# Forward pass with attention, recurrent, MLP, spatial-gating and linear-attention blocks

A Trainium2 kernel in Tile, and a series of changes to it. Each change is traced through the code, then its result is given.

The kernel streams its weights as a fixed list of units: `emit_raw` loads all but the first on the sync queue into three `raw` buffers, and `emit_hl` splits each half into an F32R high part and low part on the Scalar and Vector engines. `use` hands out the units in that list order, and `xstat` and `wstat` multiply the split weights with split activations on the Tensor engine, with tokens or features on the output partitions. PSUM is divided into four `acc` banks and four `mp` banks, and most evictions go to tagged SBUF slots. Most transposes that follow an eviction are kept in `later` and emitted by `flush`, while background generators advance inside `use`. The framework derives all semaphores from tile accesses, and `after` adds issue-order edges on top.

## The inputs

The reference program's inputs, by name, type and shape:

~~~text
x: float32 [1, 256, 1024]
meta_tokens: float32 [16, 1024]
w_in: float32 [1, 1024, 6144]
w_na_out: float32 [1, 512, 1024]
w_hg_out: float32 [1, 512, 1024]
w_o: float32 [1, 1024, 1024]
w_up: float32 [1, 1024, 4096]
w_down: float32 [1, 4096, 1024]
norm_mix: float32 [1, 1024]
norm_mlp: float32 [1, 1024]
norm_final: float32 [1024]
hg_norm: float32 [1, 512]
na_rpb: float32 [1, 8, 15, 31]
hg_lb_logits: float32 [2, 2, 512]
c_2: float32 [1, 1024]
ada_w_2: float32 [2, 1024, 3072]
ada_b_2: float32 [2, 3072]
norm_g_2: float32 [2, 1024]
even_in_w_2: float32 [1, 1024, 5120]
pool_w_2: float32 [1, 4, 256, 256]
pool_scale_2: float32 [1, 1024]
sgu_norm_g_2: float32 [1, 1024]
sgu_w_2: float32 [1, 8, 128, 128]
sgu_b_2: float32 [1, 8, 128]
even_out_w_2: float32 [1, 2048, 1024]
odd_in_w_2: float32 [1, 1024, 7184]
gla_gate_w_2: float32 [1, 16, 512]
gla_gate_b_2: float32 [1, 512]
gla_norm_g_2: float32 [1, 4, 256]
odd_out_w_2: float32 [1, 2048, 1024]
final_g_2: float32 [1024]
~~~

## The kernel

This version passes the check below. Parts that the changes do not touch are left out, as marked.

~~~python
from contextlib import ExitStack, contextmanager
import concourse.bass as bass
import concourse.tile as tile
from concourse import mybir
from concourse._compat import with_exitstack
F32 = mybir.dt.float32
F32R = mybir.dt.float32r
BF16 = mybir.dt.bfloat16
U8 = mybir.dt.uint8
AF = mybir.ActivationFunctionType
ALU = mybir.AluOpType
AX = mybir.AxisListType
D = 1024
EPS = 1e-6
NRAW, NHL, TA, TB, QD = 3, 6, 3, 6, 3
LOW, URGENT, HP, HB = 400, 300, 100, 16
LAG = 16
TF, P1, P2, P3 = 5, 4, 6, 8
B1, B3, B4, L2, L3 = 2925, 2500, 2500, 1200, 1500
C_LV = 0
C_ID = 896
C_WIN = C_ID + 128
C_GLA = C_WIN + 80
C_CUM = C_GLA + 128
C_RC = C_CUM + 128
C_N = C_RC + 64
R_C, R_MIX, R_MLP, R_FIN, R_NG, R_LB, R_ADA, R_SGB = 0, 8, 16, 24, 32, 48, 64, 112
def consts():
    import numpy as np
    c = np.zeros((128, C_N), np.float32)
    p = np.arange(128)
    c[:, C_ID:C_ID + 128] = np.eye(128)
    for i in range(7):
        a, b = p[:, None] >> i, p[None, :] >> i
        c[:, 128 * i:128 * i + 128] = (a ^ b) == 1
    for hf in (0, 1):
        col = 32 * hf + 31 - p % 32
        key = 24 * hf + np.arange(40)
        s = np.clip(col - 8, 0, 48)
        ok = (key[None, :] >= s[:, None]) & (key[None, :] < s[:, None] + 16)
        c[:, C_WIN + 40 * hf:C_WIN + 40 * hf + 40] = np.where(ok, 0.0, -1e30)
    t = np.arange(128)
    c[:, C_GLA:C_GLA + 128] = p[:, None] <= t[None, :]
    c[:, C_CUM:C_CUM + 128] = ((p[:, None] <= t[None, :]) & (p[:, None] // 64 == t[None, :] // 64)) / 16.0
    for g, w in enumerate((2, 4, 8, 16)):
        c[:, C_RC + 16 * g:C_RC + 16 * g + 16] = 1.0 / np.minimum(np.arange(16) + 1, w)
    return c
@with_exitstack
def kernel_body(
    ctx: ExitStack,
    tc: tile.TileContext,
    x, meta, w_in, w_na_out, w_hg_out, w_o, w_up, w_down, hg_norm, na_rpb,
    ada_w, ada_b, even_in_w, pool_w, pool_scale, sgu_norm_g, sgu_w, even_out_w,
    odd_in_w, gla_gate_w, gla_gate_b, gla_norm_g, odd_out_w, final_g, norm_final,
    vecs, cst, out, dbg=None,
):
    nc = tc.nc
    V, S, T, G = nc.vector, nc.scalar, nc.tensor, nc.gpsimd
    dbg = dbg or {}
    cp = ctx.enter_context(tc.tile_pool(name="cp", bufs=1))
    rawp = ctx.enter_context(tc.tile_pool(name="rawp", bufs=NRAW))
    hlp = ctx.enter_context(tc.tile_pool(name="hlp", bufs=NHL))
    slot = ctx.enter_context(tc.tile_pool(name="slot", bufs=1))
    tmp = ctx.enter_context(tc.tile_pool(name="tmp", bufs=2))
    accp = ctx.enter_context(tc.tile_pool(name="accp", bufs=4, space=bass.MemoryType.PSUM))
    mp = ctx.enter_context(tc.tile_pool(name="mp", bufs=4, space=bass.MemoryType.PSUM))
    uid = [0]
    def nm(s):
        uid[0] += 1
        return f"{s}_{uid[0]}"
    def mt(i, shape, dt=F32, name="m"):
        return slot.tile(shape, dt, name=nm(name), tag=f"m{i}")
    def lt(i, shape, dt=F32, name="l"):
        return slot.tile(shape, dt, name=nm(name), tag=f"l{i}")
    def ta(p=128, n=512, dt=F32):
        return tmp.tile([p, n], dt, name=nm("ta"), tag="ta", bufs=TA)
    def tb(p=128, n=512, dt=F32):
        return tmp.tile([p, n], dt, name=nm("tb"), tag="tb", bufs=TB)
    def acc():
        return accp.tile([128, 512], F32, name=nm("acc"), tag="acc")
    def mps():
        return mp.tile([128, 512], F32, name=nm("mp"), tag="mp")
    def small(shape, bufs=8, dt=F32):
        n = 1
        for k in shape[1:]:
            n *= k
        return tmp.tile(shape, dt, name=nm("sm"), tag=f"sm{n}", bufs=bufs)
    def f(ap):
        return ap.bitcast(F32)
    def dump(name, ap):
        if name in dbg:
            nc.sync.dma_start(out=dbg[name], in_=ap)
    ident = cp.tile([128, 128], F32, name="ident")
    cs = cp.tile([128, C_N - C_WIN], F32, name="cs")
    lvl = cp.tile([128, 896], U8, name="lvl")
    vrow = cp.tile([128, 128], F32, name="vrow")
    vc = cp.tile([128, 128], F32, name="vc")
    h = [cp.tile([128, D], F32, name=f"h{t}") for t in range(2)]
    def C(o, n):
        return cs[:, o - C_WIN:o - C_WIN + n]
    ones_r = cp.tile([128, 128], F32R, name="ones_r")
    V.memset(f(ones_r), 1.0)
    zero1 = cp.tile([128, 1], F32, name="zero1")
    G.memset(zero1, 0.0)
    mhalf = cp.tile([128, 8], F32, name="mhalf")
# ... lines 106 to 108 left out
    def add_units(key, w, k0, c0):
        units.append((key, w[k0:k0 + 512, c0:c0 + 512].rearrange("(k p) n -> p k n", p=128)))
# ... lines 111 to 121 left out
    def add_up(j):
        for k in range(2):
            add_units(("up", j, k), w_up, 512 * k, 512 * j)
    def add_down(j):
        for n in range(2):
            add_units(("dn", j, n), w_down, 512 * j, 512 * n)
# ... lines 128 to 132 left out
    EV = [("v0", 2048), ("v1", 2560), ("a0", 0), ("a1", 512), ("u0", 1024), ("u1", 1536)]
# ... lines 134 to 143 left out
    OD = [("sv0", 4112), ("sq0", 2064), ("sk0", 3088), ("sv1", 4624), ("sq1", 2576), ("sk1", 3600),
          ("gq", 0), ("gk", 512), ("gv0", 1024), ("gv1", 1536)]
    for n, c0 in OD:
        for k in range(2):
            add_units((n, k), odd_in_w, 512 * k, c0)
    for j in (2, 3, 0, 1):
        for k in range(2):
            add_units(("og", j, k), odd_in_w, 512 * k, 5136 + 512 * j)
    for j in (2, 3, 0, 1):
        for n in range(2):
            add_units(("oo", j, n), odd_out_w, 512 * j, 512 * n)
    raw_t, hl_t = {}, {}
    borrowed = {}
    cap = [1 << 30]
    BORROW = {("v0", 0): (("m8", "m9"), ("m10", "m11")), ("v0", 1): (("l0", "l1"), ("l2", "m18")),
              ("wo", 1, 1): (("m7", "m12"), ("m13", "m14")),
              ("up", 0, 0): (("m15", "m16"), ("m17", "m18")), ("up", 0, 1): (("l0", "m4"), ("m5", "m6")),
              ("sv0", 0): (("m15", "l1"), ("m18", "l2")), ("sv0", 1): (("m4", "m5"), ("m10", "m11"))}
    st = {"raw": 0, "hl": 0, "use": 0, "grp": 0}
    def emit_raw(n):
        while st["raw"] < min(n, len(units)):
            i = st["raw"]
            t = rawp.tile([128, 2048], F32, name=nm("raw"), tag="raw")
            src = units[i][1]
            d = t.rearrange("p (k n) -> p k n", n=src.shape[2])
            for k in (slice(0, 2), slice(2, 4)) if i < QD else (slice(None),):
                nc.sync.dma_start(out=d[:, k], in_=src[:, k])
            raw_t[i] = t
            st["raw"] += 1
    for key, tags in BORROW.items():
        i = [u[0] for u in units].index(key)
        for k, g in enumerate(tags):
            borrowed[2 * i + k] = g
    @contextmanager
    def capped(key):
        cap[0] = 2 * [u[0] for u in units].index(key)
        yield
        cap[0] = 1 << 30
    def emit_hl(i0):
        while st["hl"] < min(2 * len(units), cap[0]):
            i = st["hl"]
            if i not in borrowed and sum(k not in borrowed for k in range(i0, i)) >= NHL:
                break
            emit_raw(i // 2 + 1)
            r = raw_t[i // 2][:, 1024 * (i % 2):1024 * (i % 2) + 1024]
            if i in borrowed:
                hi, lo = (slot.tile([128, 2, 512], F32R, name=nm("wb"), tag=g) for g in borrowed[i])
            else:
                hi = hlp.tile([128, 2, 512], F32R, name=nm("whi"), tag="whi")
                lo = hlp.tile([128, 2, 512], F32R, name=nm("wlo"), tag="wlo")
            S.activation(out=hi.rearrange("p k n -> p (k n)"), in_=r, func=AF.Copy)
            V.tensor_tensor(out=lo.rearrange("p k n -> p (k n)"), in0=r,
                            in1=f(hi.rearrange("p k n -> p (k n)")), op=ALU.subtract)
            hl_t[i] = (hi, lo)
            st["hl"] += 1
    later = []
    def flush(n=None):
        for _ in range(len(later) if n is None else n):
            with urgent():
                later.pop(0)()
# ... lines 204 to 207 left out
    last_t, last_mm = [], []
    def after(instructions):
        es = ExitStack()
        for ins in instructions:
            es.enter_context(tc.issue_after(ins.ins))
        return es
    @contextmanager
    def flushed(n):
        last_t.clear()
        flush(n)
        with after(last_t):
            yield
    def urgent():
        return tc.high_priority(offset=URGENT)
# ... lines 222 to 240 left out
    beside = []
    def group():
        st["grp"] += 1
        es, n = ExitStack(), 0
        while n < len(beside) and beside[n][0] <= st["grp"] - LAG:
            n += 1
        if n:
            es.enter_context(tc.issue_after(beside[n - 1][1]))
            del beside[:n]
        return es
    def bg_drain(low=False):
        while bg or low and lbg:
            bg_step(1e9, 1e9 if low else 0)
    def use(key, budget=None):
        i = st["use"]
        assert units[i][0] == key, (units[i][0], key)
        with after(behind):
            emit_hl(2 * i)
        behind.clear()
        emit_raw(max(i, st["hl"] // 2 - NHL // 2) + NRAW)
        st["use"] += 1
        bg_step(budget or base[0], base[1])
        q = [hl_t.pop(2 * i), hl_t.pop(2 * i + 1)]
        return [(q[k // 2][0][:, k % 2], q[k // 2][1][:, k % 2]) for k in range(4)]
    def xstat(ps, xs, ws, first, last):
        n = len(xs)
        for k in range(n):
# ... lines 268 to 270 left out
            last_mm[:] = [T.matmul(ps, lhsT=xl, rhs=wh, start=False, stop=last and k == n - 1)]
    def wstat(ps, xs, ws, b, first, last):
        n = len(xs)
        for k in range(n):
            (xh, xl), (wh, wl) = xs[k], ws[k]
            c = slice(128 * b, 128 * b + 128)
            T.matmul(ps, lhsT=wh[:, c], rhs=xh, start=first and k == 0, stop=False)
            T.matmul(ps, lhsT=wh[:, c], rhs=xl, start=False, stop=False)
            T.matmul(ps, lhsT=wl[:, c], rhs=xh, start=False, stop=last and k == n - 1)
    def wstat_unit(name, xT, n, evict, budget=None):
        w0 = use((name, 0), budget)
        nl = len(later)
# ... lines 283 to 289 left out
        for b in range(4):
            with group():
                wstat(ps[b][:, 0:n], xs[4:8], w1, b, False, True)
            evict(b, ps[b][:, 0:n])
    def tok(xT, k, t):
        hh, ll = xT[k // 4]
        return hh[:, k % 4, 128 * t:128 * t + 128], ll[:, k % 4, 128 * t:128 * t + 128]
    def xstat_unit(keys, xT, evict, budget=None, tfirst=False, ps=None):
        ps = ps or [acc(), acc()]
        if tfirst:
            ws = use(keys[0], budget) + use(keys[1], budget)
            for t in range(2):
                nl = len(later)
                xs = [tok(xT, k, t) for k in range(8)]
                xstat(ps[t], xs[:TF], ws[:TF], True, False)
                with flushed(nl):
                    xstat(ps[t], xs[TF:], ws[TF:], False, True)
                evict(t, ps[t])
        else:
            for i in range(2):
                ws = use(keys[i], budget)
                nl = len(later)
                for t in range(2):
                    with group():
                        xstat(ps[t], [tok(xT, 4 * i + k, t) for k in range(4)], ws, i == 0, i == 1)
                    if i == 1:
                        evict(t, ps[t])
                flush(nl)
    def transposes(src, n=4):
        ps = mps()
        for b in range(n):
            last_t[:] = [T.transpose(out=ps[:, 128 * b:128 * b + 128], in_=src[:, 128 * b:128 * b + 128],
                                     identity=ident)]
        return ps
    def split_bank(ps, hi, lo, scale=None):
        if scale is None:
            return (S.activation(out=hi, in_=ps, func=AF.Copy),
                    V.tensor_tensor(out=lo, in0=ps, in1=f(hi), op=ALU.subtract))
        else:
            S.activation(out=hi, in_=ps, func=AF.Copy, scale=scale)
            V.scalar_tensor_tensor(out=lo, in0=ps, scalar=scale, in1=f(hi), op0=ALU.mult, op1=ALU.subtract)
    def rstd_of(ms, cols=1, halve=False):
# ... lines 332 to 334 left out
        return r
    def rpow(parts):
        p = parts.shape[0]
        tot, r = small([p, 1], bufs=8), small([p, 1], bufs=8)
        V.tensor_reduce(out=tot, in_=parts, axis=AX.X, op=ALU.add)
        G.tensor_tensor(out=r, in0=tot, in1=mhalf[0:p, 0:1], op=ALU.pow)
        return r
    def sq_mean(src, accum=None, of=None):
        n = src.shape[1]
        j = tmp.tile([128, 1024], BF16, name=nm("junk"), tag="junk", bufs=1)
        a = small([src.shape[0], 1], bufs=8) if accum is None else accum
        S.activation(out=j[0:src.shape[0], 0:n], in_=src, func=AF.Square, scale=float(of or n) ** -0.5, accum_out=a)
        return a
    gr = {}
    cols = cp.tile([128, 2, 16], F32, name="cols")
    csil = cp.tile([128, 8], F32, name="csil")
    def ada(l, js, slots):
        if 4 in js:
            gr[l] = mt(13 + l, [128, D], name="gr")
        parts = [(j, k2) for j in js for k2 in range(4)]
        ws = []
        def load(i):
            if i < len(parts):
                j, k2 = parts[i]
                w = slot.tile([128, 2, 512], F32, name=nm("adw"), tag=slots[i % len(slots)])
                nc.gpsimd.dma_start(out=w, in_=ada_w[l, 256 * k2:256 * k2 + 256, 512 * j:512 * j + 512]
                                    .rearrange("(k p) n -> p k n", p=128))
                ws.append(w)
        for i in range(len(slots)):
            load(i)
        i = len(slots)
        yield 3000
        for j in js:
            a = tb()
            G.memset(a, 0.0)
            nc.gpsimd.dma_start(out=a[0:1], in_=ada_b[l:l + 1, 512 * j:512 * j + 512])
            for k2 in range(4):
                w = ws.pop(0)
                for k in range(2):
                    kk = 2 * k2 + k
                    V.scalar_tensor_tensor(out=a, in0=w[:, k], scalar=csil[:, kk:kk + 1], in1=a,
                                           op0=ALU.mult, op1=ALU.add)
                load(i)
                i += 1
# ... lines 379 to 402 left out
    one_row = cp.tile([1, 128], F32, name="one_row")
# ... lines 404 to 407 left out
    w0 = rawp.tile([128, 2048], F32, name="raw0", tag="raw")
    w0v = w0.rearrange("p (k n) -> p k n", n=512)
    nc.sync.dma_start(out=w0v[:, 0:2], in_=units[0][1][:, 0:2])
    nc.sync.dma_start(out=h[1], in_=x[128:256])
    nc.sync.dma_start(out=w0v[:, 2:4], in_=units[0][1][:, 2:4])
    raw_t[0] = w0
    st["raw"] = 1
    emit_raw(2)
    hm = mt(4, [16, D], name="hm")
    nc.sync.dma_start(out=hm, in_=meta)
    nc.sync.dma_start(out=vrow, in_=vecs)
    emit_raw(NRAW)
    xT = [(mt(0, [128, 4, 272], F32R, "xh0"), mt(1, [128, 4, 272], F32R, "xl0")),
          (mt(2, [128, 4, 272], F32R, "xh1"), mt(3, [128, 4, 272], F32R, "xl1"))]
    xn = [mt(5, [128, D], name="xn0"), mt(6, [128, D], name="xn1"), mt(7, [16, D], name="xnm")]
    def norm_in(t, src, parts):
        p = src.shape[0]
        q = small([p, 3])
        G.memset(q, EPS)
        for i in range(parts):
            n = D // parts
            sq_mean(src[:, n * i:n * i + n], q[:, i:i + 1], D)
        r = rpow(q[:, 0:parts + 1])
        for i in range(2):
            c = slice(512 * i, 512 * i + 512)
            V.scalar_tensor_tensor(out=xn[t][:, c], in0=src[:, c], scalar=r, in1=g_ps[i][0:p],
                                   op0=ALU.mult, op1=ALU.mult)
    def split_in(t, g):
        ps = transposes(xn[t][:, 512 * g:512 * g + 512]).rearrange("p (k t) -> p k t", k=4)
        c = slice(128 * t, 128 * t + 128)
        split_bank(ps, xT[g][0][:, :, c], xT[g][1][:, :, c])
    def first_split(n):
        cap[0] = n
        emit_hl(0)
        cap[0] = 1 << 30
    norm_in(0, h[0], 2)
    first_split(1)
    split_in(0, 0)
    first_split(2)
    norm_in(1, h[1], 1)
    split_in(1, 0)
    first_split(3)
# ... lines 450 to 452 left out
    def meta_in():
        norm_in(2, hm, 1)
        ps = mps()
        for k in range(8):
            T.transpose(out=ps[:, 16 * k:16 * k + 16], in_=xn[2][:, 128 * k:128 * k + 128], identity=ident[0:16, 0:16])
        pv_ = ps[:, 0:128].rearrange("p (k t) -> p k t", k=8)
        for g in range(2):
            split_bank(pv_[:, 4 * g:4 * g + 4], xT[g][0][:, :, 256:272], xT[g][1][:, :, 256:272])
    gg = mt(6, [128, 2, 512], name="gg")
    hgn_b = slot.tile([128, 512], F32, name="hgn_b", tag="c0")
    nc.sync.dma_start(out=hgn_b, in_=hg_norm.to_broadcast([128, 512]))
    def ev_gh(t, ps):
        S.activation(out=gg[:, t], in_=ps, func=AF.Tanh, scale=0.5)
        V.scalar_tensor_tensor(out=gg[:, t], in0=gg[:, t], scalar=1.0, in1=ps, op0=ALU.add, op1=ALU.mult)
        V.tensor_tensor(out=gg[:, t], in0=gg[:, t], in1=hgn_b, op=ALU.mult)
    xstat_unit([("gh", 0), ("gh", 1)], xT, ev_gh)
    meta_in()
    nc.sync.dma_start(out=cs, in_=cst[:, C_WIN:])
    lvf = mt(8, [128, 896], name="lvf")
    nc.sync.dma_start(out=lvf, in_=cst[:, 0:896])
    G.tensor_copy(out=lvl, in_=lvf)
    pv = mps()
    T.transpose(out=pv[:, 0:128], in_=vrow, identity=ident)
    V.tensor_copy(out=vc, in_=pv[:, 0:128])
    lbd = small([128, 8])
    V.tensor_tensor(out=lbd.rearrange("p (d h) -> p d h", d=2),
                    in0=vc[:, R_LB:R_LB + 16].rearrange("p (d l h) -> p d l h", d=2, l=2)[:, :, 0],
                    in1=vc[:, R_LB:R_LB + 16].rearrange("p (d l h) -> p d l h", d=2, l=2)[:, :, 1], op=ALU.subtract)
    fc = cp.tile([128, 4, 8], F32, name="fc")
    lbt = small([128, 8])
    S.activation(out=lbt, in_=lbd, func=AF.Tanh, scale=0.5)
    for o, m, a in ((0, -0.25, 0.25), (1, 0.25, 0.75), (2, 0.125, -0.125), (3, -0.125, 0.125)):
        V.tensor_scalar(out=fc[:, o], in0=lbt, scalar1=m, scalar2=a, op0=ALU.mult, op1=ALU.add)
    S.activation(out=csil, in_=vc[:, R_C:R_C + 8], func=AF.Tanh, scale=0.5)
    V.tensor_scalar(out=csil, in0=csil, scalar1=0.5, scalar2=0.5, op0=ALU.mult, op1=ALU.add)
    V.tensor_tensor(out=csil, in0=csil, in1=vc[:, R_C:R_C + 8], op=ALU.mult)
    KEYS = (((0, 4, 0), 160), ((3, 1, 0), (0, 3, 56), 40))
    bias = [lt(hf, [128, 8, 176], name=f"bias{hf}") for hf in range(2)]
    def bias_loads():
        for hf in range(2):
            raw = mt(10 + hf, [128, 8, 133], name="braw")
            for r in range(4):
                src = bass.AP(tensor=na_rpb.tensor, offset=na_rpb.offset + (7 - r) * 31 - 16 - 8 * hf,
                              ap=[[1, 32], [465, 8], [1, 133]])
                nc.sync.dma_start(out=raw[32 * r:32 * r + 32], in_=src)
            for hd in range(8):
                rv = raw[:, hd]
                for r0, n, o in KEYS[hd // 2 % 2][:-1]:
                    rows = bass.AP(tensor=rv.tensor, offset=rv.offset + 31 * r0, ap=[list(rv.ap[0]), [31, n], [1, 40]])
                    G.tensor_tensor(out=bias[hf][:, hd, o:o + 40 * n].rearrange("p (j c) -> p j c", j=n), in0=rows,
                                    in1=C(C_WIN + 40 * hf, 40).unsqueeze(1).to_broadcast([128, n, 40]), op=ALU.add)
                o = KEYS[hd // 2 % 2][-1]
                G.memset(bias[hf][:, hd, o:o + 16], 0.0)
            yield 0
    kT = lt(2, [128, 4, 2, 176], name="kT")
    NAV = {}
    def grid(ps):
        return bass.AP(tensor=ps.tensor, offset=ps.offset, ap=[list(ps.ap[0]), [24, 2], [64, 4], [1, 40]])
    def to_keys(dst, ps, eng, runs):
        for r0, n, o in runs[:-1]:
# ... lines 513 to 521 left out
    def ev_kn(b, ps):
        to_keys(kT[:, b], ps, b % 2, KEYS[b % 2])
# ... lines 524 to 635 left out
    def ev_z(fd, kd, d):
        def ev(b, ps):
            i = 4 * d + b
            col = lambda o: fc[:, o, i:i + 1]
            S.activation(out=kd[:, b], in_=ps, func=AF.Tanh, scale=0.5)
            S.activation(out=fd[:, b], in_=kd[:, b], func=AF.Identity, scale=col(0), bias=col(1))
            V.tensor_scalar(out=kd[:, b], in0=kd[:, b], scalar1=col(2), scalar2=col(3), op0=ALU.mult, op1=ALU.add)
        return ev
    def ev_q(b, ps):
        q = qq[b // 2][:, 1, b % 2]
        S.activation(out=q, in_=ps, func=AF.Tanh, scale=0.5)
        V.scalar_tensor_tensor(out=q, in0=q, scalar=1.0, in1=ps, op0=ALU.add, op1=ALU.mult)
# ... lines 648 to 652 left out
    vhm = cp.tile([128, 512], F32, name="vhm")
    G.memset(vhm, 0.0)
    hg = {}
    def hgrn():
# ... lines 657 to 677 left out
        def halves(X, n, half):
            return X[:, :, 0:n * 2 * b].rearrange("p h (n two b) -> p h n two b", two=2, b=b)[:, :, :, half, :]
# ... lines 680 to 695 left out
        def chain(b):
            return tc.high_priority(offset=HP if b >= HB else 0)
        pairs = [slice(0, 2), slice(2, 4)]
        keys(1, slice(0, 4))
        while b <= 128:
# ... lines 701 to 724 left out
            Tbv = Tb[:, :, 0:2 * nb2].rearrange("p h (n two) -> p h n two", two=2)
            def up(X, n, half, Tv):
                o = halves(X, n, half)
                nh = X.shape[1]
                if b == 1:
                    V.tensor_tensor(out=o[..., 0], in0=o[..., 0], in1=Tv, op=ALU.mult)
                elif n == 1:
                    V.tensor_tensor(out=o[:, :, 0], in0=o[:, :, 0], in1=Tv.to_broadcast([128, nh, b]), op=ALU.mult)
                else:
                    V.tensor_tensor(out=o, in0=o, in1=Tv.unsqueeze(3).to_broadcast([128, nh, n, b]), op=ALU.mult)
# ... lines 735 to 816 left out
    def ev_gate(n, j):
        def ev(t, ps):
            if j == 0:
                gates[n, t] = (lt(1 + t, [128, D], name="ga") if n == "ga" else mt(16 + t, [128, D], name="gn"))
            S.activation(out=gates[n, t][:, 512 * j:512 * j + 512], in_=ps, func=AF.Tanh, scale=0.5)
# ... lines 822 to 848 left out
            def tail(t=t, n=n, c=c):
                p2 = transposes(mix[t][:, c]).rearrange("p (k t) -> p k t", k=4)
                split_bank(p2, mT[n][0][:, :, 128 * t:128 * t + 128], mT[n][1][:, :, 128 * t:128 * t + 128], 0.5)
            later.append(tail)
        flush(nl)
    dump("mix0", mix[0])
    def out_proj(key, js, xTs, evict, budget=None, ps=None, drain=False, at=8, halves=False):
        first = ps is None
        ps = ps or {(t, n): acc() for n in range(2) for t in range(2)}
        piece = {k: [(p, 0, 512)] for k, p in ps.items()}
        if halves:
            piece[1, 1] = [(ps[1, 1][:, 0:256], 0, 256), (mps()[:, 0:256], 256, 512)]
        seq = [(j, n) for j in js for n in range(2)]
        for j, n in seq[:-3]:
            w = use((key, j, n), budget)
            nl = len(later)
            for t in range(2):
                for p, a, b in piece[t, n]:
                    xstat(p, [tok(xTs[j], k, t) for k in range(4)], cut(w, a, b), first and j == js[0], False)
            flush(nl)
        if drain:
            bg_drain(True)
        ws = [(j, n, use((key, j, n), budget)) for j, n in seq[-3:]]
        for t in range(2):
            nl = len(later)
            for i, (j, n, w) in enumerate(ws):
                xs = [tok(xTs[j], k, t) for k in range(4)]
                st_, sp = first and j == js[0], j == js[-1]
                k = min(max(at - 4 * i, 0), 4) if t else 4
                for p, a, b in piece[t, n]:
                    wc = cut(w, a, b)
                    if k:
                        with after(last_mm if t or i else ()):
                            xstat(p, xs[:k], wc[:k], st_, sp and k == 4)
                    if k < 4:
                        with flushed(nl) if 4 * i <= at else after(last_mm):
                            xstat(p, xs[k:], wc[k:], st_ and not k, sp)
                    if sp:
                        evict(t, n, p, a, b)
    def cut(w, a, b):
        return [(wh[:, a:b], wl[:, a:b]) for wh, wl in w]
    def mod_T(l, t, src, dst):
        with urgent():
            for g in range(2):
                p2 = transposes(src[:, 512 * g:512 * g + 512])
                m = ta()
                for k in range(4):
                    kk = 4 * g + k
                    o, i = m[:, 128 * k:128 * k + 128], p2[:, 128 * k:128 * k + 128]
                    sc, sf = cols[:, l, kk:kk + 1], cols[:, l, 8 + kk:9 + kk]
                    if k % 2:
                        V.tensor_scalar(out=o, in0=i, scalar1=sc, scalar2=sf, op0=ALU.mult, op1=ALU.add)
                    else:
                        S.activation(out=o, in_=i, func=AF.Identity, scale=sc, bias=sf)
                c = slice(128 * t, 128 * t + 128)
                mod_last[:] = split_bank(m.rearrange("p (k t) -> p k t", k=4), dst[g][0][:, :, c], dst[g][1][:, :, c])
    x2T = [(mt(8, [128, 4, 256], F32R, "uh0"), mt(9, [128, 4, 256], F32R, "ul0")),
           (mt(10, [128, 4, 256], F32R, "uh1"), mt(11, [128, 4, 256], F32R, "ul1"))]
    rml = [None, None]
    sqs = [cp.tile([128, 4], F32, name=f"sqs{t}") for t in range(2)]
    for t in range(2):
        G.memset(sqs[t], 0.0)
        G.memset(sqs[t][:, 3:4], EPS)
    def ev_wo(t, n, ps, a, b):
        c = slice(512 * n, 512 * n + 512)
        with urgent():
            V.tensor_tensor(out=h[t][:, c], in0=ps, in1=h[t][:, c], op=ALU.add)
        def tail():
            with urgent():
                p2 = transposes(h[t][:, c])
                hh, ll = x2T[n]
                for k in range(4):
                    o = (slice(None), k, slice(128 * t, 128 * t + 128))
                    pk = p2[:, 128 * k:128 * k + 128]
                    g = vc[:, R_MLP + 4 * n + k:R_MLP + 4 * n + k + 1]
                    mod_last[:] = [
                        S.activation(out=hh[o], in_=pk, func=AF.Copy, scale=g),
                        V.scalar_tensor_tensor(out=ll[o], in0=pk, scalar=g, in1=f(hh[o]), op0=ALU.mult, op1=ALU.subtract)]
        later.append(tail)
        sq_mean(h[t][:, c], sqs[t][:, n:n + 1], D)
        if n == 1:
            rml[t] = rpow(sqs[t])
    with capped(("up", 1, 0)):
        out_proj("wo", range(2), {0: mT[0:1], 1: mT[1:2]}, ev_wo, at=P1)
    dump("h1", h[0])
    base[1] = L2
    def up(j):
        ps = [mps(), mps()]
        hT = mt(4 + 2 * (j % 2), [128, 4, 256], F32R, "hh"), mt(5 + 2 * (j % 2), [128, 4, 256], F32R, "hl")
        def ev(t, p):
            r = ta()
            S.activation(out=r, in_=p, func=AF.Relu, scale=rml[t])
            S.activation(out=r, in_=r, func=AF.Square)
            def tail():
                p2 = transposes(r).rearrange("p (k t) -> p k t", k=4)
                c = slice(128 * t, 128 * t + 128)
                split_bank(p2, hT[0][:, :, c], hT[1][:, :, c])
            later.append(tail)
        xstat_unit([("up", j, 0), ("up", j, 1)], x2T, ev, tfirst=j == 0, ps=ps)
        return [hT]
    dps = {}
    def down(j, hT):
        if j == 0:
            for n in range(2):
                for t in range(2):
                    dps[t, n] = acc()
        for n in range(2):
            w = use(("dn", j, n))
            nl = len(later)
            for t in range(2):
                xstat(dps[t, n], [tok(hT, k, t) for k in range(4)], w, j == 0, False)
            flush(nl)
    ada_slots = ["m15", "m16", "m17", "m18"]
    with capped(("up", 1, 0)):
        hTs = {0: up(0)}
    behind.extend(mod_last)
    lbg.append(ada(0, range(6), ada_slots))
    lbg.append(ada(1, (0, 1), ada_slots))
    for j in range(1, 8):
        hTs[j] = up(j)
        if j < 7:
            down(j - 1, hTs.pop(j - 1))
    nf_b = mt(12, [128, D], name="nf_b")
    nc.sync.dma_start(out=nf_b, in_=norm_final.to_broadcast([128, D]))
    hT0 = [(mt(0, [128, 4, 256], F32R, "eh0"), mt(1, [128, 4, 256], F32R, "el0")),
           (mt(2, [128, 4, 256], F32R, "eh1"), mt(3, [128, 4, 256], F32R, "el1"))]
    x1r = [None, None]
    def ev_dn(t, n, ps, a, b):
        c = slice(512 * n, 512 * n + 512)
        if n == 0:
            q = sqd[t] = small([128, 5], bufs=2)
            G.memset(q[:, 4:5], EPS * EPS)
        q = sqd[t]
        with urgent():
            u = ta()
            V.tensor_tensor(out=u, in0=ps, in1=h[t][:, c], op=ALU.add)
            V.tensor_tensor(out=h[t][:, c], in0=u, in1=nf_b[:, c], op=ALU.mult)
            sq_mean(u, q[:, n:n + 1], D / EPS)
            sq_mean(h[t][:, c], q[:, 2 + n:3 + n], D)
            if n == 1:
                r = rpow(q)
                xn = mt((14, 4)[t], [128, D], name="xn")
                for i in range(2):
                    c = slice(512 * i, 512 * i + 512)
                    V.tensor_scalar(out=xn[:, c], in0=h[t][:, c], scalar1=r, scalar2=None, op0=ALU.mult)
                later.append(lambda: mod_T(0, t, xn, hT0))
        if n == 1:
            s1 = small([128, 1], bufs=8)
            V.tensor_reduce(out=s1, in_=q[:, 0:2], axis=AX.X, op=ALU.add)
            x1r[t] = cp.tile([128, 1], F32, name=f"x1r{t}")
            G.tensor_scalar(out=x1r[t], in0=s1, scalar1=1.0 / EPS, scalar2=EPS, op0=ALU.mult, op1=ALU.add)
            G.tensor_tensor(out=x1r[t], in0=x1r[t], in1=mhalf[:, 0:1], op=ALU.pow)
    sqd = {}
# ... lines 1002 to 1019 left out
    def ev_v(j):
        def ev(t, ps):
            c = slice(512 * j, 512 * j + 512)
            sq_mean(ps, ssv[:, 2 * t + j:2 * t + j + 1], D)
            vv = vn[t].rearrange("p h d -> p (h d)")
            V.tensor_tensor(out=vv[:, c], in0=ps, in1=sg_b[:, c], op=ALU.mult)
            if j == 1:
                s = small([128, 1], bufs=8)
                V.tensor_tensor(out=s, in0=ssv[:, 2 * t:2 * t + 1], in1=ssv[:, 2 * t + 1:2 * t + 2], op=ALU.add)
                r = rstd_of(s)
                S.activation(out=vv, in_=vv, func=AF.Copy, scale=r)
# ... lines 1031 to 1045 left out
    def ev_a(j):
        def ev(b, ps):
            S.activation(out=aT[j][:, b, 16:272], in_=ps, func=AF.Copy)
        return ev
# ... lines 1050 to 1056 left out
        def sh(o, i, d):
            V.tensor_tensor(out=o[..., 16:272], in0=i[..., 16:272], in1=i[..., 16 - d:272 - d], op=ALU.add)
# ... lines 1059 to 1082 left out
    def ev_u(j):
        def ev(t, ps):
            S.activation(out=ypre[t][1][:, 512 * j:512 * j + 512], in_=ps, func=AF.Copy)
        return ev
# ... lines 1087 to 1123 left out
    def gate_units(key, order, xT, yT, slots):
        for j in order:
            yT[j] = [tuple(slot.tile([128, 4, 256], F32R, name=nm("yT"), tag=slots[j][i]) for i in range(2))]
            def ev(t, ps, j=j):
                s = ta()
                S.activation(out=s, in_=ps, func=AF.Silu)
                y = ypre[t][j // 2][:, 512 * (j % 2):512 * (j % 2) + 512]
                V.tensor_tensor(out=s, in0=s, in1=y, op=ALU.mult)
                def tail():
                    p2 = transposes(s).rearrange("p (k t) -> p k t", k=4)
                    c = slice(128 * t, 128 * t + 128)
                    split_bank(p2, yT[j][0][0][:, :, c], yT[j][0][1][:, :, c])
                later.append(tail)
# ... lines 1137 to 1167 left out
    def ev_sv(j):
        def ev(t, ps):
            S.activation(out=svt[t][:, 512 * j:512 * j + 512], in_=ps, func=AF.Copy)
        return ev
    sq = [mt(4 + i, [128, 4, 256], name="sq") for i in range(2)]
    sk = [mt(10 + i, [128, 4, 256], name="sk") for i in range(2)]
    def ev_T(dst, scale):
        def ev(b, ps):
            S.activation(out=dst[:, b], in_=ps, func=AF.Copy, scale=scale)
        return ev
    ypre = [[None, mt((12, 17)[t], [128, D], name="yd")] for t in range(2)]
    def stick(h0):
        for hd in range(h0, h0 + 4):
# ... lines 1181 to 1193 left out
            for s0, n in ((0, 128), (128, 256)):
                V.memset(e[:, s0 + n - 1:s0 + n], 1.0)
                V.tensor_tensor_scan(out=e[:, s0:s0 + n - 1][:, ::-1], data0=a[:, s0 + 1:s0 + n][:, ::-1],
                                     data1=zero1.to_broadcast([128, n - 1]), initial=1.0, op0=ALU.mult, op1=ALU.add)
            V.scalar_tensor_tensor(out=e, in0=th, scalar=1.0, in1=e, op0=ALU.add, op1=ALU.mult)
            yield 1400
            pt = transposes(e, 3)
            w = tb(128, 384)
            S.activation(out=w, in_=pt[:, 0:384], func=AF.Copy, scale=0.5)
            po = mps()
            c = slice(128 * hd, 128 * hd + 128)
            T.matmul(po[:, 0:128], lhsT=w[:, 0:128], rhs=svt[0][:, c], start=True, stop=True)
            T.matmul(po[:, 128:256], lhsT=w[:, 128:256], rhs=svt[0][:, c], start=True, stop=False)
            T.matmul(po[:, 128:256], lhsT=w[:, 256:384], rhs=svt[1][:, c], start=False, stop=True)
            V.tensor_copy(out=ypre[0][1][:, c], in_=po[:, 0:128])
            S.activation(out=ypre[1][1][:, c], in_=po[:, 128:256], func=AF.Copy)
            yield 250
        if h0 == 4:
            dump("yd", ypre[1][1])
    GA = {}
    glw = cp.tile([128, 8, 16], F32, name="glw")
    nc.sync.dma_start(out=glw, in_=odd_in_w[:, 2048:2064].rearrange("(k p) n -> p k n", p=128))
    glr = cp.tile([128, 8, 32], F32R, name="glr")
    split_bank(glw, glr[:, :, 0:16], glr[:, :, 16:32])
    gw3 = slot.tile([33, 512], F32, name="gw3", tag="c0")
    nc.sync.dma_start(out=gw3[0:16], in_=gla_gate_w)
    nc.sync.dma_start(out=gw3[16:32], in_=gla_gate_w)
    nc.sync.dma_start(out=gw3[32:33], in_=gla_gate_b)
    def gla_gate():
        pg = mps()
        for k in range(8):
            hh, ll = hT1[k // 4]
            T.matmul(pg[0:32, 0:256], lhsT=glr[:, k], rhs=hh[:, k % 4], start=k == 0, stop=False)
            T.matmul(pg[0:32, 0:256], lhsT=glr[:, k], rhs=ll[:, k % 4], start=False, stop=k == 7)
        gT = tb(33, 256)
        V.memset(gT[32:33], 1.0)
        V.tensor_copy(out=gT[0:32], in_=pg[0:32, 0:256])
        yield 500
        ls = lt(2, [128, 2, 512], name="ls")
        pz = [mps() for _ in range(2)]
        for t in range(2):
            T.matmul(pz[t], lhsT=gT[:, 128 * t:128 * t + 128], rhs=gw3, start=True, stop=True)
            S.activation(out=ls[:, t], in_=pz[t], func=AF.Abs)
        la = ls.rearrange("p t c -> p (t c)")
        S.activation(out=la, in_=la, func=AF.Exp, scale=-1.0)
        S.activation(out=la, in_=la, func=AF.Ln, bias=1.0)
        for t in range(2):
            V.scalar_tensor_tensor(out=ls[:, t], in0=pz[t], scalar=0.0, in1=ls[:, t], op0=ALU.min, op1=ALU.subtract)
        yield 1200
        eb = mt(13, [128, 4, 256], name="eb")
        ei = mt(15, [128, 4, 256], name="ei")
        ee = mt(16, [128, 4, 256], name="ee")
        GA["e"] = eb, ei, ee
        for hp in range(2):
            ps = mps()
            for k in range(2):
                hd = 2 * hp + k
                for t in range(2):
                    T.matmul(ps[:, 256 * k + 128 * t:256 * k + 128 * t + 128], lhsT=ls[:, t, 128 * hd:128 * hd + 128],
                             rhs=C(C_CUM, 128), start=True, stop=True)
            hs = slice(2 * hp, 2 * hp + 2)
            fl = lambda X: X[:, hs].rearrange("p h t -> p (h t)")
            S.activation(out=fl(eb), in_=ps, func=AF.Exp)
            S.activation(out=fl(ei), in_=ps, func=AF.Exp, scale=-1.0)
            bl = small([128, 8])
            pc = ps.rearrange("p (n c) -> p n c", c=64)
            V.tensor_copy(out=bl, in_=pc[:, :, 63])
            e3 = fl(ee).rearrange("p (n c) -> p n c", c=64)
            V.tensor_tensor(out=e3, in0=bl.unsqueeze(2).to_broadcast([128, 8, 64]), in1=pc, op=ALU.subtract)
            S.activation(out=fl(ee), in_=fl(ee), func=AF.Exp)
            yield 900
# ... lines 1265 to 1276 left out
    def ev_gv(j):
        def ev(t, ps):
            S.activation(out=gvt[t][:, 512 * j:512 * j + 512], in_=ps, func=AF.Copy)
        return ev
# ... lines 1281 to 1346 left out
    for j in range(2):
        xstat_unit([(f"gv{j}", 0), (f"gv{j}", 1)], hT1, ev_gv(j))
    bg.append(gla_out())
    oT = {}
# ... lines 1351 to 1354 left out
    gate_units("og", (3, 0, 1), hT1, oT, oslots)
    fg_b = mt(12, [128, D], name="fg_b")
    nc.sync.dma_start(out=fg_b, in_=final_g.to_broadcast([128, D]))
    def ev_oo(t, n, ps, a, b):
        c = slice(512 * n + a, 512 * n + b)
        resid(1, t, n, ps, a, b)
        if n == 0:
            G.tensor_tensor(out=h[t][:, c], in0=h[t][:, c], in1=fg_b[:, c], op=ALU.mult)
        if n == 1 and b == 512:
            r = rpow(sqs[t])
            S.activation(out=h[t][:, 0:512], in_=h[t][:, 0:512], func=AF.Copy, scale=r)
            nc.scalar.dma_start(out=out[128 * t:128 * t + 128, 0:512], in_=h[t][:, 0:512])
            V.scalar_tensor_tensor(out=h[t][:, 512:1024], in0=h[t][:, 512:1024], scalar=r, in1=fg_b[:, 512:1024],
                                   op0=ALU.mult, op1=ALU.mult)
            nc.sync.dma_start(out=out[128 * t:128 * t + 128, 512:1024], in_=h[t][:, 512:1024])
    out_proj("oo", (2, 3, 0, 1), oT, ev_oo, halves=True)
def arrays_of(inputs):
    import numpy as np
    g = {k: np.ascontiguousarray(np.asarray(v)) for k, v in inputs.items()}
    rows = lambda a: a.reshape(-1, 128)
    vecs = np.concatenate([
        rows(g["c_2"]), rows(g["norm_mix"]), rows(g["norm_mlp"]), rows(g["norm_final"]), rows(g["norm_g_2"]),
        rows(g["hg_lb_logits"]), rows(g["ada_b_2"]), rows(g["sgu_b_2"]),
        np.zeros((8, 128), np.float32),
    ])
    a = [
        ("x", g["x"][0]), ("meta", g["meta_tokens"]), ("w_in", g["w_in"][0]), ("w_na_out", g["w_na_out"][0]),
        ("w_hg_out", g["w_hg_out"][0]), ("w_o", g["w_o"][0]), ("w_up", g["w_up"][0]), ("w_down", g["w_down"][0]),
        ("hg_norm", g["hg_norm"]), ("na_rpb", g["na_rpb"].reshape(1, -1)), ("ada_w", g["ada_w_2"]),
        ("ada_b", g["ada_b_2"]), ("even_in_w", g["even_in_w_2"][0]), ("pool_w", g["pool_w_2"][0]),
        ("pool_scale", g["pool_scale_2"]), ("sgu_norm_g", g["sgu_norm_g_2"]), ("sgu_w", g["sgu_w_2"][0]),
        ("even_out_w", g["even_out_w_2"][0]), ("odd_in_w", g["odd_in_w_2"][0]), ("gla_gate_w", g["gla_gate_w_2"][0]),
        ("gla_gate_b", g["gla_gate_b_2"]), ("gla_norm_g", g["gla_norm_g_2"].reshape(1, -1)),
        ("odd_out_w", g["odd_out_w_2"][0]), ("final_g", g["final_g_2"].reshape(1, -1)),
        ("norm_final", g["norm_final"].reshape(1, -1)), ("vecs", vecs), ("cst", consts()),
    ]
    return a
def kernel(**inputs):
# ... lines 1393 to 1399 left out
    for name, a in arrays_of(inputs):
        a = _np.ascontiguousarray(a)
        arrays[f"in_{name}_dram"] = a
        args.append(nc.dram_tensor(f"in_{name}_dram", a.shape, _mybir.dt.from_np(a.dtype), kind="ExternalInput").ap())
    args.append(nc.dram_tensor("out_0_dram", (256, D), F32, kind="ExternalOutput").ap())
# ... lines 1405 to 1409 left out
~~~

## The check

Each version is built for the chip and then run in the instruction-level simulator with its race detector on. The run must end, and the outputs must be finite and agree with the reference within bounds. A version can fail by a data race (a PSUM bank conflict among them), a semaphore race, a deadlock, NaN or inf, wrong values, a read of memory that it has not written, or a refusal by the build. The simulator fills memory that was never written with NaN and refuses most reads of bytes that still belong to an earlier tile. Tile gives a tile its slot at its first write; tiles of one tag take their slots in the order in which the code first writes them, while other ready work may be reordered; a deadlock over slots is found when the kernel is built.

## Change 1, to the kernel above

~~~diff
--- before.py
+++ after.py
@@ -904,7 +904,7 @@
                 mod_last[:] = split_bank(m.rearrange("p (k t) -> p k t", k=4), dst[g][0][:, :, c], dst[g][1][:, :, c])
     x2T = [(mt(8, [128, 4, 256], F32R, "uh0"), mt(9, [128, 4, 256], F32R, "ul0")),
            (mt(10, [128, 4, 256], F32R, "uh1"), mt(11, [128, 4, 256], F32R, "ul1"))]
-    rml = [None, None]
+    rml, rml2 = [None, None], [None, None]
     sqs = [cp.tile([128, 4], F32, name=f"sqs{t}") for t in range(2)]
     for t in range(2):
         G.memset(sqs[t], 0.0)
@@ -928,23 +928,43 @@
         sq_mean(h[t][:, c], sqs[t][:, n:n + 1], D)
         if n == 1:
             rml[t] = rpow(sqs[t])
+            rml2[t] = cp.tile([128, 1], F32, name=f"rml2{t}")
+            G.tensor_tensor(out=rml2[t], in0=rml[t], in1=rml[t], op=ALU.mult)
     with capped(("up", 1, 0)):
         out_proj("wo", range(2), {0: mT[0:1], 1: mT[1:2]}, ev_wo, at=P1)
     dump("h1", h[0])
     base[1] = L2
     def up(j):
-        ps = [mps(), mps()]
         hT = mt(4 + 2 * (j % 2), [128, 4, 256], F32R, "hh"), mt(5 + 2 * (j % 2), [128, 4, 256], F32R, "hl")
+        ps = [mps() for _ in range(4 if j else 2)]
+        if j:
+            xs = [(hh[:, k], ll[:, k]) for hh, ll in x2T for k in range(4)]
+            for i in range(2):
+                w = use(("up", j, i))
+                nl = len(later)
+                for b in range(4):
+                    with group():
+                        wstat(ps[b][:, 0:256], xs[4 * i:4 * i + 4], w, b, i == 0, i == 1)
+                    if i and b % 2 == 0:
+                        r = ta()
+                    if i:
+                        S.activation(out=r[:, 256 * (b % 2):256 * (b % 2) + 256], in_=ps[b][:, 0:256], func=AF.Relu)
+                    if i and b % 2:
+                        S.activation(out=r, in_=r, func=AF.Square)
+                        c = slice(b - 1, b + 1)
+                        split_bank(r.rearrange("p (k t) -> p k t", k=2), hT[0][:, c], hT[1][:, c])
+                flush(nl)
+            return [hT]
         def ev(t, p):
             r = ta()
-            S.activation(out=r, in_=p, func=AF.Relu, scale=rml[t])
+            S.activation(out=r, in_=p, func=AF.Relu)
             S.activation(out=r, in_=r, func=AF.Square)
             def tail():
                 p2 = transposes(r).rearrange("p (k t) -> p k t", k=4)
                 c = slice(128 * t, 128 * t + 128)
                 split_bank(p2, hT[0][:, :, c], hT[1][:, :, c])
             later.append(tail)
-        xstat_unit([("up", j, 0), ("up", j, 1)], x2T, ev, tfirst=j == 0, ps=ps)
+        xstat_unit([("up", j, 0), ("up", j, 1)], x2T, ev, tfirst=True, ps=ps)
         return [hT]
     dps = {}
     def down(j, hT):
@@ -981,7 +1001,7 @@
         q = sqd[t]
         with urgent():
             u = ta()
-            V.tensor_tensor(out=u, in0=ps, in1=h[t][:, c], op=ALU.add)
+            V.scalar_tensor_tensor(out=u, in0=ps, scalar=rml2[t], in1=h[t][:, c], op0=ALU.mult, op1=ALU.add)
             V.tensor_tensor(out=h[t][:, c], in0=u, in1=nf_b[:, c], op=ALU.mult)
             sq_mean(u, q[:, n:n + 1], D / EPS)
             sq_mean(h[t][:, c], q[:, 2 + n:3 + n], D)
~~~

The change drops the `rml[t]` scale from the Relu in `up`, multiplies by `rml2[t]` in `ev_dn`, and computes `up` for `j` above 0 through `wstat` in four `mps` tiles. Two things are to be checked: whether `rml2[t]` in `ev_dn` gives the sum the scale it had, and whether the four `ps` tiles can share the `mp` slots with other work without a deadlock.

`rml[t]` is a positive number per token, so squaring `Relu` of the scaled input equals `rml[t]` squared times the square of the unscaled `Relu`. Both branches of `up` now leave the scale out. `down` passes `tok(hT, k, t)` as the stationary operand, so rows of `dps[t, n]` are tokens and the factor comes out of the sum. `scalar=rml2[t]` puts it back once per row, from a `cp` tile of its own. The `wstat` outputs have features on partitions and 256 tokens in columns, which is the layout of `hT`, so no transpose is needed.

`mp` has four slots, and `ps[0]` to `ps[3]` fill them at `i == 0`. For `j` of 1, `flush(nl)` then emits the tail left by `up(0)`, whose `mps()` tile is fifth. It waits for the `Relu` that reads `ps[0]` at `i == 1`. That `Relu` needs matmuls over `x2T` and weights, and a `ta` slot: the tail's `r` and two new ones make `TA` = 3. Nothing there needs the fifth tile, so the matmuls go ahead and the slot is freed. For later `j` no tail of `up` is waiting in `later`.

Verdict: it passes the check.

Result: the version passed the check.

## Change 2, on top of change 1

~~~diff
--- before.py
+++ after.py
@@ -18,7 +18,7 @@
 TF, P1, P2, P3 = 5, 4, 6, 8
 B1, B3, B4, L2, L3 = 2925, 2500, 2500, 1200, 1500
 C_LV = 0
-C_ID = 896
+C_ID = 224
 C_WIN = C_ID + 128
 C_GLA = C_WIN + 80
 C_CUM = C_GLA + 128
@@ -30,9 +30,11 @@
     c = np.zeros((128, C_N), np.float32)
     p = np.arange(128)
     c[:, C_ID:C_ID + 128] = np.eye(128)
+    masks = np.zeros((128, 896), np.uint8)
     for i in range(7):
         a, b = p[:, None] >> i, p[None, :] >> i
-        c[:, 128 * i:128 * i + 128] = (a ^ b) == 1
+        masks[:, 128 * i:128 * i + 128] = (a ^ b) == 1
+    c[:, C_LV:C_LV + 224] = masks.view(np.float32)
     for hf in (0, 1):
         col = 32 * hf + 31 - p % 32
         key = 24 * hf + np.arange(40)
@@ -153,6 +155,7 @@
         for n in range(2):
             add_units(("oo", j, n), odd_out_w, 512 * j, 512 * n)
     raw_t, hl_t = {}, {}
+    raw_ins = []
     borrowed = {}
     cap = [1 << 30]
     BORROW = {("v0", 0): (("m8", "m9"), ("m10", "m11")), ("v0", 1): (("l0", "l1"), ("l2", "m18")),
@@ -167,7 +170,7 @@
             src = units[i][1]
             d = t.rearrange("p (k n) -> p k n", n=src.shape[2])
             for k in (slice(0, 2), slice(2, 4)) if i < QD else (slice(None),):
-                nc.sync.dma_start(out=d[:, k], in_=src[:, k])
+                raw_ins[:] = [nc.sync.dma_start(out=d[:, k], in_=src[:, k])]
             raw_t[i] = t
             st["raw"] += 1
     for key, tags in BORROW.items():
@@ -357,7 +360,7 @@
             if i < len(parts):
                 j, k2 = parts[i]
                 w = slot.tile([128, 2, 512], F32, name=nm("adw"), tag=slots[i % len(slots)])
-                nc.gpsimd.dma_start(out=w, in_=ada_w[l, 256 * k2:256 * k2 + 256, 512 * j:512 * j + 512]
+                nc.sync.dma_start(out=w, in_=ada_w[l, 256 * k2:256 * k2 + 256, 512 * j:512 * j + 512]
                                     .rearrange("(k p) n -> p k n", p=128))
                 ws.append(w)
         for i in range(len(slots)):
@@ -467,10 +470,8 @@
         V.tensor_tensor(out=gg[:, t], in0=gg[:, t], in1=hgn_b, op=ALU.mult)
     xstat_unit([("gh", 0), ("gh", 1)], xT, ev_gh)
     meta_in()
-    nc.sync.dma_start(out=cs, in_=cst[:, C_WIN:])
-    lvf = mt(8, [128, 896], name="lvf")
-    nc.sync.dma_start(out=lvf, in_=cst[:, 0:896])
-    G.tensor_copy(out=lvl, in_=lvf)
+    with after(raw_ins):
+        nc.sync.dma_start(out=cs, in_=cst[:, C_WIN:])
     pv = mps()
     T.transpose(out=pv[:, 0:128], in_=vrow, identity=ident)
     V.tensor_copy(out=vc, in_=pv[:, 0:128])
@@ -489,14 +490,17 @@
     KEYS = (((0, 4, 0), 160), ((3, 1, 0), (0, 3, 56), 40))
     bias = [lt(hf, [128, 8, 176], name=f"bias{hf}") for hf in range(2)]
     def bias_loads():
+        raw = [mt(10 + i, [128, 4, 141], name="braw") for i in range(2)]
+        with after(raw_ins):
+            for i in range(2):
+                for r in range(4):
+                    src = bass.AP(tensor=na_rpb.tensor, offset=na_rpb.offset + 4 * 465 * i + (7 - r) * 31 - 24,
+                                  ap=[[1, 32], [465, 4], [1, 141]])
+                    nc.sync.dma_start(out=raw[i][32 * r:32 * r + 32], in_=src)
+            nc.sync.dma_start(out=lvl.bitcast(F32), in_=cst[:, C_LV:C_LV + 224])
         for hf in range(2):
-            raw = mt(10 + hf, [128, 8, 133], name="braw")
-            for r in range(4):
-                src = bass.AP(tensor=na_rpb.tensor, offset=na_rpb.offset + (7 - r) * 31 - 16 - 8 * hf,
-                              ap=[[1, 32], [465, 8], [1, 133]])
-                nc.sync.dma_start(out=raw[32 * r:32 * r + 32], in_=src)
             for hd in range(8):
-                rv = raw[:, hd]
+                rv = raw[hd // 4][:, hd % 4, 8 - 8 * hf:]
                 for r0, n, o in KEYS[hd // 2 % 2][:-1]:
                     rows = bass.AP(tensor=rv.tensor, offset=rv.offset + 31 * r0, ap=[list(rv.ap[0]), [31, n], [1, 40]])
                     G.tensor_tensor(out=bias[hf][:, hd, o:o + 40 * n].rearrange("p (j c) -> p j c", j=n), in0=rows,
@@ -1001,7 +1005,7 @@
         q = sqd[t]
         with urgent():
             u = ta()
-            V.scalar_tensor_tensor(out=u, in0=ps, scalar=rml2[t], in1=h[t][:, c], op0=ALU.mult, op1=ALU.add)
+            V.tensor_tensor(out=u, in0=ps, in1=h[t][:, c], op=ALU.add)
             V.tensor_tensor(out=h[t][:, c], in0=u, in1=nf_b[:, c], op=ALU.mult)
             sq_mean(u, q[:, n:n + 1], D / EPS)
             sq_mean(h[t][:, c], q[:, 2 + n:3 + n], D)
@@ -1236,9 +1240,10 @@
     glr = cp.tile([128, 8, 32], F32R, name="glr")
     split_bank(glw, glr[:, :, 0:16], glr[:, :, 16:32])
     gw3 = slot.tile([33, 512], F32, name="gw3", tag="c0")
-    nc.sync.dma_start(out=gw3[0:16], in_=gla_gate_w)
-    nc.sync.dma_start(out=gw3[16:32], in_=gla_gate_w)
-    nc.sync.dma_start(out=gw3[32:33], in_=gla_gate_b)
+    with after(raw_ins):
+        nc.sync.dma_start(out=gw3[0:16], in_=gla_gate_w)
+        nc.sync.dma_start(out=gw3[16:32], in_=gla_gate_w)
+        nc.sync.dma_start(out=gw3[32:33], in_=gla_gate_b)
     def gla_gate():
         pg = mps()
         for k in range(8):
@@ -1382,11 +1387,14 @@
             G.tensor_tensor(out=h[t][:, c], in0=h[t][:, c], in1=fg_b[:, c], op=ALU.mult)
         if n == 1 and b == 512:
             r = rpow(sqs[t])
-            S.activation(out=h[t][:, 0:512], in_=h[t][:, 0:512], func=AF.Copy, scale=r)
-            nc.scalar.dma_start(out=out[128 * t:128 * t + 128, 0:512], in_=h[t][:, 0:512])
-            V.scalar_tensor_tensor(out=h[t][:, 512:1024], in0=h[t][:, 512:1024], scalar=r, in1=fg_b[:, 512:1024],
-                                   op0=ALU.mult, op1=ALU.mult)
-            nc.sync.dma_start(out=out[128 * t:128 * t + 128, 512:1024], in_=h[t][:, 512:1024])
+            c = slice(0, 512)
+            S.activation(out=h[t][:, c], in_=h[t][:, c], func=AF.Copy, scale=r)
+            nc.scalar.dma_start(out=out[128 * t:128 * t + 128, c], in_=h[t][:, c])
+            for k in range(2):
+                c = slice(512 + 256 * k, 768 + 256 * k)
+                V.scalar_tensor_tensor(out=h[t][:, c], in0=h[t][:, c], scalar=r, in1=fg_b[:, c],
+                                       op0=ALU.mult, op1=ALU.mult)
+                nc.sync.dma_start(out=out[128 * t:128 * t + 128, c], in_=h[t][:, c])
     out_proj("oo", (2, 3, 0, 1), oT, ev_oo, halves=True)
 def arrays_of(inputs):
     import numpy as np
~~~

The change packs the masks into 224 columns loaded straight into `lvl`, reshapes the `bias_loads` tiles, moves or orders several loads on the sync queue, splits the last output store, and makes `ev_dn` add `ps` and `h[t]` directly. Two things are to be checked: whether each `rv` window in `bias_loads` covers the intended `na_rpb` entries, and whether the projection added in `ev_dn` carries the factor `rml[t]` squared.

Each `raw[i]` holds heads 4i to 4i+3, loaded from offset `4 * 465 * i + (7 - r) * 31 - 24`. The view `raw[hd // 4][:, hd % 4, 8 - 8 * hf:]` starts 8 - 8·hf columns in, so it begins at 465·hd + (7 - r)·31 - 16 - 8·hf, the start that the version it starts from used. The farthest read is 31·3 + 39 = 132, plus 8 for `hf` of 0, which is column 140 of 141. The windows cover the intended entries.

`x2T` is built in `ev_wo` from `h[t]` with only the gain `g` as its scale. In the version it starts from, both `Relu` calls in `up` carry no scale, so `dps` holds a projection without any normalization. `rml2[t]` is still computed, but `ev_dn` was its place of use, and that line is now `V.tensor_tensor(out=u, in0=ps, in1=h[t][:, c], op=ALU.add)`.

A row whose `rml[t]` is 0.5 adds its projection four times too large. The later `rpow(q)` scales the whole row, so it cannot restore the ratio of projection to `h[t]`, and the outputs are wrong.

Verdict: it gives wrong values.

Result: the version gave wrong values.

~~~text
output 0 (1, 256, 1024): relative error 5.678e-01 (under 2e-2 is asked for); farthest at (0, 121, 299): -0.23824672400951385 for 5.658777236938477
~~~

## Change 3, to the kernel above

~~~diff
--- before.py
+++ after.py
@@ -904,7 +904,7 @@
                 mod_last[:] = split_bank(m.rearrange("p (k t) -> p k t", k=4), dst[g][0][:, :, c], dst[g][1][:, :, c])
     x2T = [(mt(8, [128, 4, 256], F32R, "uh0"), mt(9, [128, 4, 256], F32R, "ul0")),
            (mt(10, [128, 4, 256], F32R, "uh1"), mt(11, [128, 4, 256], F32R, "ul1"))]
-    rml = [None, None]
+    rml, rml2 = [None, None], [None, None]
     sqs = [cp.tile([128, 4], F32, name=f"sqs{t}") for t in range(2)]
     for t in range(2):
         G.memset(sqs[t], 0.0)
@@ -928,6 +928,8 @@
         sq_mean(h[t][:, c], sqs[t][:, n:n + 1], D)
         if n == 1:
             rml[t] = rpow(sqs[t])
+            rml2[t] = cp.tile([128, 1], F32, name=f"rml2{t}")
+            G.tensor_tensor(out=rml2[t], in0=rml[t], in1=rml[t], op=ALU.mult)
     with capped(("up", 1, 0)):
         out_proj("wo", range(2), {0: mT[0:1], 1: mT[1:2]}, ev_wo, at=P1)
     dump("h1", h[0])
@@ -944,7 +946,7 @@
                 c = slice(128 * t, 128 * t + 128)
                 split_bank(p2, hT[0][:, :, c], hT[1][:, :, c])
             later.append(tail)
-        xstat_unit([("up", j, 0), ("up", j, 1)], x2T, ev, tfirst=j == 0, ps=ps)
+        xstat_unit([("up", j, 0), ("up", j, 1)], x2T, ev, tfirst=True, ps=ps)
         return [hT]
     dps = {}
     def down(j, hT):
@@ -981,7 +983,7 @@
         q = sqd[t]
         with urgent():
             u = ta()
-            V.tensor_tensor(out=u, in0=ps, in1=h[t][:, c], op=ALU.add)
+            V.scalar_tensor_tensor(out=u, in0=ps, scalar=rml2[t], in1=h[t][:, c], op0=ALU.mult, op1=ALU.add)
             V.tensor_tensor(out=h[t][:, c], in0=u, in1=nf_b[:, c], op=ALU.mult)
             sq_mean(u, q[:, n:n + 1], D / EPS)
             sq_mean(h[t][:, c], q[:, 2 + n:3 + n], D)
~~~

The change computes `rml2[t]` as the square of `rml[t]`, multiplies `ps` by it in `ev_dn`, and passes `tfirst=True` for every `up` unit. Two things are to be checked: whether the weight tiles held by both `use` calls under `tfirst` fit the `whi` and `wlo` slots, and whether the `rml[t]` normalization enters the sum `u` exactly once across `up` and `ev_dn`.

Under `tfirst`, `use` for unit i lets `emit_hl(2 * i)` run until six halves that are not borrowed, 2i to 2i+5, fill the `NHL` = 6 slots of `whi` and `wlo`. The second `use` emits 2i+6 and 2i+7, which need the slots of 2i and 2i+1. The matmuls that free these read halves 2i to 2i+3, already in their slots. They do not depend on the two waiting halves, so they go ahead and no circle of waits closes.

`ev` in `up` keeps `S.activation(out=r, in_=p, func=AF.Relu, scale=rml[t])`, and the `Square` after it makes `r` carry `rml[t]` squared. `down` is linear with tokens on the rows, so `ps` reaches `ev_dn` with that full factor already in it.

`ev_dn` then multiplies `ps` by `rml2[t]`, which is `rml[t]` times `rml[t]`. The projection enters `u` with the fourth power: where `rml[t]` is 0.5 it has 1/16 in place of 1/4, while `h[t]` enters unscaled. The later `rpow(q)` scales the row as a whole and leaves this ratio wrong.

Verdict: it gives wrong values.

Result: the version gave wrong values.

~~~text
output 0 (1, 256, 1024): relative error 5.205e-01 (under 2e-2 is asked for); farthest at (0, 0, 505): 4.507637977600098 for -1.7495872974395752
~~~
